# A change to a kernel

A Trainium2 kernel in raw Bass. Each change is traced through the code before it is run; then its result is given, and at the end why.

## The inputs

From the reference program:

~~~python
D_MODEL = 1024
BATCH = 1
SEQ = 512
DEPTH = 1
CONV_W = D_MODEL // 2
N_HEADS = 8
HEAD_DIM = (D_MODEL - CONV_W) // N_HEADS
ATTN_W = N_HEADS * HEAD_DIM
IN_COLS = 3 * CONV_W + 3 * ATTN_W
CONV_K = 3
D_FF = 2816
PLE_DIM = 256
DILATED_PAIRS = ((128, 1), (512, 4), (2048, 16))
BLOCK = 128
EPS = 1e-6
MIX_WIDTH = D_MODEL
A_HEADS = 4
A_DV = MIX_WIDTH // 2 // A_HEADS
A_DK = A_DV // 2
B_HEADS = 4
B_DV = MIX_WIDTH // 2 // B_HEADS
B_DK = B_DV // 2
A_QK = A_HEADS * A_DK
A_V = A_HEADS * A_DV
B_QK = B_HEADS * B_DK
B_V = B_HEADS * B_DV
GLA_RANK = 16
GLA_GATE_TEMP = 16.0
CONV_W_2 = 3
CHUNK = 64
IN_WIDTHS = (2 * A_QK, A_V, A_V, 4 * A_HEADS, B_QK, B_QK, B_V, B_V, 2 * GLA_RANK)
IN_COLS_2 = 2 * A_QK + A_V + A_V + 4 * A_HEADS + B_QK + B_QK + B_V + B_V + 2 * GLA_RANK
_drawn_inputs = setup_inputs
def setup_inputs(seed=0):
    out = dict(first_inputs(seed))
    for name, value in second_inputs(seed + 1).items():
        if name != "x":
            out[name + "_2"] = value
    return out
def setup_inputs(seed=0):
    import zlib
    import numpy as np
    out = dict(_drawn_inputs(seed))
    spreads = {}
    factors = {'conv_b': 7.12,
     'ffn_conv_b': 8.0,
     'g_ple': 6.096,
     'mlstm_conv_b_2': 4.954,
     'mlstm_norm_2': 3.201,
     'gla_b_2': 34.865,
     'ffn_conv_b_2': 6.084,
     'gla_norm_2': 5.644}
    for name, (base, spread) in spreads.items():
        noise = np.random.default_rng([zlib.crc32(name.encode()), seed]).standard_normal(out[name].shape)
        drawn = base * np.exp(spread * noise) if base else spread * noise
        out[name] = __import__('jax').numpy.asarray(drawn.astype(out[name].dtype))
    for name, factor in factors.items():
        out[name] = (out[name] * factor).astype(out[name].dtype)
    return out
~~~

## The kernel

This version passes the check below. Parts that the changes do not touch are left out, as marked.

~~~python
from contextlib import ExitStack
import concourse.bass as bass
from concourse import mybir
F32 = mybir.dt.float32
F32R = mybir.dt.float32r
ALU = mybir.AluOpType
ACT = mybir.ActivationFunctionType
P = 128
T = 512
NT = T // P
D = 1024
DK = D // P
# ... lines 13 to 21 left out
NS = 6
# ... lines 23 to 42 left out
UNITS = {}
def _unit_table():
    at = 0
    for name, n in (("qk", 8), ("v", 4), ("conv", 12), ("wo", 8), ("ffn", 2 * FC), ("down", 32),
# ... lines 47 to 49 left out
        UNITS[name] = (at, n)
# ... lines 51 to 58 left out
def build(nc, dram, out):
    ctx = ExitStack()
    with ctx:
# ... lines 62 to 76 left out
        AH = put("AH", [P, DK, T], F32R)
        AL = put("AL", [P, DK, T], F32R)
        WL_at = base[0]
        RAW = put("RAW", [P, NS, UW], F32)
        WL = put("WL", [P, NS, UW], F32R, WL_at)
        WH = put("WH", [P, NS, UW], F32R)
        TMP_at = base[0]
        TMP = put("TMP", [P, 4, T], F32)
# ... lines 85 to 87 left out
        RS = put("RS", [P, T], F32)
# ... lines 89 to 136 left out
        MIX = put("MIX", [P, DK, T], F32, S_at + 32 * KB)
        MIX2 = put("MIX2", [P, DK, T], F32, A_at)
        PS = ctx.enter_context(nc.psum_tensor("PS", [P, 8, T], F32))
        CUMP = PS[:, 2:4, :]
        pb = [PS[:, i, :] for i in range(8)]
        def sem(name):
            return ctx.enter_context(nc.semaphore(name))
        def prm(name, i=0, rows=slice(0, P)):
            return PRM[rows, PCOLS[name] + i:PCOLS[name] + i + 1]
        def at(t, i, j=0, per=1):
            return t[:, per * i + j, :]
        def prm_at(name, off, i, per, j):
            c = PCOLS[name] + off + j + per * i
            return PRM[:, c:c + 1]
        def ge(eng, s, v, more=0):
            if isinstance(s, Stage):
                s, more = s.sem, more + s.base
            eng.wait_ge(s, v + more)
        def wait(eng, s, i, per, v):
            if per * i + v > 0:
                ge(eng, s, per * i + v)
        CG = COL[:, 0:128].rearrange("p (t g r) -> p t g r", t=NT, g=4)
        BSS, MSS, DN, NRM = COL[:, 128:144], COL[:, 144:160], COL[:, 164:172], COL[:, 172:204]
        LOGS = (TMP[:, 0:2, :], AQ[:])
        MINS = (TMP[:, 2:4, :], AK[:])
        DIST = ((TMP[:, 2:4, :], AO[:, 0:2, :]), (TMP[:, 2:4, :], KQT[:, 0, :, :]))
        def level(l):
            return LVB[:, l, :, :] if l < 2 else LVS[:, l - 2, :, :]
        ROW = tuple(ROWS[0:8, i, :] for i in range(4))
        MROWS = (PAD[0:8, 1, 0:T], SQ[0:8, 0, :])
        EPS_C, EPS64_C, ONE_C = prm("eps", 0), prm("eps", 1), prm("eps", 2)
        s_raw = [sem(f"s_raw{i}") for i in range(NS)]
        s_hi = sem("s_hi")
        s_split = sem("s_split")
        s_used = sem("s_used")
        s_xin = [sem(f"s_xin{i}") for i in range(4)]
        s_prm = sem("s_prm")
        s_cst = sem("s_cst")
        s_bt = sem("s_bt")
        s_out = sem("s_out")
        s_pad = sem("s_pad")
        s_vc = sem("s_vc")
        s_ac = sem("s_ac")
        ALL = ("mix", "ffn", "ple", "mix2", "post", "ffn2", "fpost")
        SPLIT = tuple(n for n in ALL if n not in ("post", "fpost"))
        def stages(w, names, per):
            s = sem(f"s_{w}")
            return {n: Stage(s, per * i) for i, n in enumerate(names)}
        s_x = stages("x", ("ffn", "ple", "mix2", "ffn2", "fpost"), DK)
        s_gh, s_gl = stages("gh", SPLIT, DK), stages("gl", SPLIT, DK)
        s_sq, s_acc = stages("sq", ALL, DK), stages("acc", ALL, DK)
        s_ms, s_sd, s_rs = stages("ms", ALL, 1), stages("sd", ALL, 1), stages("rs", ALL, 1)
        s_z, s_zsq, s_hms, s_hsd, s_qk = (sem(f"s_{w}") for w in ("z", "zsq", "hms", "hsd", "qk"))
        s_v, s_rc, s_rcd = sem("s_v"), sem("s_rc"), sem("s_rcd")
        s_cuf, s_cx, s_c0, s_yc, s_ycsq, s_ycacc, s_ycms, s_ycsd, s_yn, s_yl = (
            sem(f"s_{w}") for w in ("cuf", "cx", "c0", "yc", "ycsq", "ycacc", "ycms", "ycsd", "yn", "yl"))
        s_s, s_sc, s_nm, s_e, s_pt, s_ptc, s_pv, s_ya, s_yss, s_yan, s_yt, s_yh = (
            sem(f"s_{w}") for w in ("s", "sc", "nm", "e", "pt", "ptc", "pv", "ya", "yss", "yan", "yt", "yh"))
        s_ynh = sem("s_ynh")
        FS = {"ffn": {}, "ffn2": {}}
        for w in ("pad", "t1", "ta", "t3", "act", "up", "h", "sh", "sl"):
            s_chunk = sem(f"s_ffn_{w}")
            FS["ffn"][w], FS["ffn2"][w] = Stage(s_chunk, 0), Stage(s_chunk, FC)
        s_pin, s_ph, s_pl, s_pgt, s_sg, s_pm, s_ppj, s_pp = (
            sem(f"s_{w}") for w in ("pin", "ph", "pl", "pgt", "sg", "pm", "ppj", "pp"))
        s_gr = sem("s_gr")
        s_gx = sem("s_gx")
        s_gm = sem("s_gm")
        s_kqc, s_xgc = sem("s_kqc"), sem("s_xgc")
        s_brr, s_bsr, s_ym, s_yg = sem("s_brr"), sem("s_bsr"), sem("s_ym"), sem("s_yg")
        s_ysr = sem("s_ysr")
        s_num = sem("s_num")
# ... lines 209 to 214 stand in the diff
        PBANK = (2, 3, 7, 1)
        s_mix, s_mix2, s_bcc = sem("s_mix"), sem("s_mix2"), sem("s_bcc")
        (s_sel, s_row, s_rw8, s_gabs, s_stk, s_stt, s_cols, s_dup, s_msk, s_gpr, s_lax, s_la, s_xg, s_lm) = (
            sem(f"s_{w}") for w in ("sel", "row", "rw8", "gabs", "stk", "stt", "cols", "dup", "msk", "gpr", "lax",
                                      "la", "xg", "lm"))
        s_vb, s_aof, s_dd, s_ee, s_lv, s_gs, s_gb, s_sad, s_sao, s_go, s_oc, s_ybq = (
            sem(f"s_{w}") for w in ("vb", "aof", "dd", "ee", "lv", "gs", "gb", "sad", "sao", "go", "oc", "ybq"))
        s_apad, s_a1, s_a3, s_aqk, s_br, s_va, s_zero = (
            sem(f"s_{w}") for w in ("apad", "a1", "a3", "aqk", "br", "va", "zero"))
        s_bc, s_ms2, s_ad, s_w, s_sw, s_mo, s_hb, s_hf, s_hst, s_gn, s_y2t, s_y2h, s_y2l = (
            sem(f"s_{w}") for w in ("bc", "ms2", "ad", "w", "sw", "mo", "hb", "hf", "hst", "gn", "y2t",
                                      "y2h", "y2l"))
        block = ctx.enter_context(nc.Block())
        def width_of(u):
            for name in ("down", "down2"):
                first = UNITS[name][0]
                if first <= u < first + 32:
                    return DOWN_TILES[(u - first) % 4] * P
            return UW
        @block.sync
        def _(sp):
            def load_x(k):
                sp.dma_start(X[:, k:k + 2, :], dram["x"][:, k:k + 2, :]).then_inc(s_xin[k // 2], 16)
            load_x(0)
            sp.dma_start(PRM[:], dram["params"]).then_inc(s_prm, 16)
            for u in range(NU):
                slot, width = u % NS, width_of(u)
# ... lines 242 to 252 stand in the diff
                sp.dma_start(out[:, k, :], X[:, k, :]).then_inc(s_out, 16)
            sp.wait_ge(s_out, 16 * DK)
        @block.gpsimd
        def _(pool):
            def split(u):
                slot, width = u % NS, width_of(u)
                if u >= NS:
                    pool.wait_ge(s_used, u - NS + 1)
                pool.wait_ge(s_raw[slot], 16 * (u // NS + 1))
                nc.gpsimd.tensor_scalar(WH[:, slot, 0:width], RAW[:, slot, 0:width], 1.0, 1.0, ALU.mult, ALU.mult
                                        ).then_inc(s_hi, 1)
                pool.wait_ge(s_hi, u + 1)
                nc.gpsimd.tensor_tensor(WL[:, slot, 0:width], RAW[:, slot, 0:width],
                                        WH[:, slot, 0:width].bitcast(F32), ALU.subtract).then_inc(s_split, 1)
# ... lines 267 to 273 stand in the diff
                                        ).then_inc(s_yan, 1)
            split_range(UNITS["wo"][0] + NS, UNITS["br"][0] + 2)
            pool.wait_ge(s_bsr, 1)
            for h in range(H2):
                y = YB[:, h, :].rearrange("p (i c) -> p i c", i=NT)
                r = BSS[:, NT * h:NT * h + NT].rearrange("p (i o) -> p i o", o=1).to_broadcast([P, NT, DV])
                nc.gpsimd.tensor_tensor(y, y, r, ALU.mult).then_inc(s_ybr, 1)
            split_range(UNITS["br"][0] + 2, UNITS["wo2"][0] + NS)
            for m in range(H2):
                pool.wait_ge(s_y2h, m + 1)
                nc.gpsimd.tensor_tensor(YL[:, H2 + m, :], BR[:, m, :], YH[:, H2 + m, :].bitcast(F32),
                                        ALU.subtract).then_inc(s_y2p, 1)
            split_range(UNITS["wo2"][0] + NS, UNITS["ffn2"][0] + NS)
            def over_rms(n, mix, done, tiles):
                ge(pool, s_rs[n], 1)
                pool.wait_ge(done, DK)
                for m in tiles:
                    nc.gpsimd.tensor_tensor(mix[:, m, :], mix[:, m, :], RS[:], ALU.mult).then_inc(s_mn, 1)
            split_range(UNITS["ffn2"][0] + NS, NU)
            over_rms("fpost", MIX2, s_mix2, range(OWN, DK))
        @block.tensor
        def _(pe):
            def mm3(o, lh, ll, rh, rl, start, stop):
                nc.tensor.matmul(o, lh, rh, start=start, stop=False)
                nc.tensor.matmul(o, lh, rl, start=False, stop=False)
                return nc.tensor.matmul(o, ll, rh, start=False, stop=stop)
            def ready(u):
                pe.wait_ge(s_split, u + 1)
            def col_tiles(u, slots, tiles, o, hi, lo, each=None, start=True, stop=True):
                s = u % NS
                for n, k in zip(slots, tiles):
                    if each is not None:
                        ge(pe, each, k + 1)
                    c = tokens(n)
                    ins = mm3(o, WH[:, s, c], WL[:, s, c], hi[:, k, :], lo[:, k, :],
                              start and n == slots[0], stop and n == slots[-1])
                return ins
            def col_unit(u, o, hi, lo, each=None):
                return col_tiles(u, range(DK), range(DK), o, hi, lo, each)
            def side_by_side(u0, banks, hi, lo, each, before):
                for n in range(len(banks)):
                    ready(u0 + n)
                for k in range(DK):
                    if k in before:
                        before[k]()
                    ge(pe, each, k + 1)
                    for n, b in enumerate(banks):
                        s = (u0 + n) % NS
                        ins = mm3(pb[b], WH[:, s, tokens(k)], WL[:, s, tokens(k)], hi[:, k, :], lo[:, k, :],
                                  k == 0, k == DK - 1)
                        if k == DK - 1:
                            ins.then_inc(s_used, 1)
            def row_unit(u, n, hi, lo, banks=4, each=None):
                s = u % NS
                if each is not None:
                    ge(pe, each, 2 * n + 2)
                for t in range(NT):
                    for kk in range(2):
                        k = 2 * n + kk
                        c = slice(kk * T, (kk + 1) * T)
                        ins = mm3(pb[banks + t], hi[:, k, tokens(t)], lo[:, k, tokens(t)], WH[:, s, c], WL[:, s, c],
                                  k == 0, k == DK - 1)
                return ins
            def statistic(n, with_columns=False, bank=6):
                ge(pe, s_acc[n], DK)
                ins = nc.tensor.matmul(pb[bank], INVD, ACC[:], start=True, stop=True)
                if with_columns:
                    for t in range(NT):
                        ins = nc.tensor.matmul(pb[bank + 1][:, t:t + 1], ACC[:, tokens(t)], INVD[:, 0:1],
                                               start=True, stop=True)
                ins.then_inc(s_ms[n].sem, 1)
            pe.wait_ge(s_cst, 16)
            u0 = UNITS["qk"][0]
            def head_sums(u):
                pe.wait_ge(s_zsq, u + 1)
                if u >= 2:
                    pe.wait_ge(s_hsd, u - 1)
                nc.tensor.matmul(pb[2 + u % 2], BONE, TMP[:, 2 + u % 2, :], start=True, stop=True
# ... lines 352 to 373 stand in the diff
                w, hp, ht = (i + 1) * P, (h % 2) * HD, h // 2
                if n == 0:
                    pe.wait_ge(s_qk, 8)
                    pe.wait_ge(s_hsd, 8)
                if n >= 2:
                    pe.wait_ge(s_sc, n - 1)
                nc.tensor.matmul(pb[2 + n % 2][:, 0:w], QT[hp:hp + HD, ht, tokens(i)], KT[hp:hp + HD, ht, 0:w],
                                 start=True, stop=True).then_inc(s_s, 1)
            def turn_step(n):
                i = NT - 1 - n // H1
                pe.wait_ge(s_e, n + 1)
                if n == 0:
                    pe.wait_ge(s_v, NT)
                if n >= 2:
                    pe.wait_ge(s_ptc, n - 1)
                for j in range(i + 1):
                    ins = nc.tensor.transpose(pb[4 + n % 2][:, tokens(j)], SC[:, n % 2, tokens(j)], IDENT)
                ins.then_inc(s_pt, 1)
            def value_step(n):
                i, h = NT - 1 - n // H1, n % H1
                pe.wait_ge(s_ptc, n + 1)
                if n >= 2:
                    pe.wait_ge(s_ya, n - 1)
                for j in range(i + 1):
                    ins = nc.tensor.matmul(pb[6 + n % 2][:, 0:HD], PT[:, n % 2, tokens(j)],
                                           V[:, j, h * HD:(h + 1) * HD], start=(j == 0), stop=(j == i))
                ins.then_inc(s_pv, 1)
            for n in range(steps + 2):
                if n < steps:
                    score_step(n)
                    for t in range(3 * n, 3 * n + 3):
                        cu, k = divmod(t, DK)
                        u = UNITS["conv"][0] + cu
                        if k == 0:
                            ready(u)
                            if cu == 0:
                                pe.wait_ge(s_z, 8)
                            if cu >= 2:
                                pe.wait_ge(s_cuf, cu - 1)
                        ins = mm3(pb[cu % 2], WH[:, u % NS, tokens(k)], WL[:, u % NS, tokens(k)],
                                  AH[:, k, :], AL[:, k, :], k == 0, k == DK - 1)
                        if k == DK - 1:
                            ins.then_inc(s_used, 1)
                if 1 <= n <= steps:
                    turn_step(n - 1)
                if n >= 2:
                    value_step(n - 2)
            pe.wait_ge(s_ycacc, CK)
            pe.wait_ge(s_cuf, 12)
            nc.tensor.matmul(pb[0], INVD, ACC[:], start=True, stop=True).then_inc(s_ycms, 1)
            def turn_attention():
                pe.wait_ge(s_ptc, steps)
                pe.wait_ge(s_ya, steps)
                for i in range(NT):
                    pe.wait_ge(s_yan, i + 1)
                    for b in range(CK):
                        ins = nc.tensor.transpose(pb[4 + b][:, tokens(i)], YA[:, i, tokens(b)], IDENT)
                ins.then_inc(s_yt, 1)
            pe.wait_ge(s_ycsd, 1)
            pe.wait_ge(s_sc, steps)
            side_by_side(UNITS["wo"][0], range(WB), YH, YL, s_yl, {CK: turn_attention})
            for m in range(WB, DK):
                ready(UNITS["wo"][0] + m)
                ge(pe, s_x["ffn"], m - WB + 1)
                col_unit(UNITS["wo"][0] + m, pb[m % WB], YH, YL).then_inc(s_used, 1)
            def ffn(f, norm, down, free):
                S, u0 = FS[f], UNITS[f][0]
                def chunk(c, each=None):
                    for w, s in enumerate((S["pad"], S["up"])):
                        u = u0 + 2 * c + w
                        ready(u)
                        wait(pe, s, 0, 1, c - FB + 1)
                        col_unit(u, pb[2 * (c % FB) + w], AH, AL, each).then_inc(s_used, 1)
                        if each is not None and w == 0:
                            statistic(norm)
                if f == "ffn2":
                    pe.wait_ge(s_mix, DK)
                    side_by_side(u0, range(4), AH, AL, s_gl[norm], {DK - 1: lambda: statistic(norm)})
                else:
                    ge(pe, s_x["ffn"], DK - 2)
                    chunk(0, s_gl[norm])
# ... lines 455 to 457 left out
                u0 = UNITS[down][0]
                def down_tile(m):
                    k0 = 0
                    wait(pe, free, 0, 1, m - 1)
                    for q, nt in enumerate(DOWN_TILES):
                        u = u0 + 4 * m + q
                        ready(u)
                        if q == 3 and m == 0:
                            ge(pe, S["sl"], FC)
# ... lines 467 to 470 left out
                ge(pe, S["sl"], FC - 1)
# ... lines 472 to 487 left out
            for m in range(DK):
# ... lines 489 to 494 left out
                col_unit(u, pb[m % 2], AH, AL, s_gl["ple"] if m == 0 else None).then_inc(s_used, 1)
            def key_query_unit(name, n, bank):
                u = UNITS[name][0] + n
                ready(u)
                col_unit(u, pb[bank], GH, GL).then_inc(s_used, 1)
# ... lines 500 to 508 left out
            ge(pe, s_sd["ple"], 1)
            for n in range(2):
                value_unit("bva", n, n, s_gl["mix2"])
# ... lines 512 to 514 left out
            col_unit(u, pb[1], GH, GL, s_gl["mix2"]).then_inc(s_used, 1)
# ... lines 516 to 520 left out
            ge(pe, s_sd["mix2"], 1)
# ... lines 522 to 587 left out
            for m in range(4):
# ... lines 589 to 592 left out
                col_unit(u, pb[4 + m % 2], GH, GL).then_inc(s_used, 1)
# ... lines 594 to 658 left out
                src = YB[:, n, :] if n < H2 else YM[:, n - H2, :]
                for i in range(NT):
                    ins = nc.tensor.transpose(pb[TBANK[n]][:, tokens(i)], src[:, tokens(i)], IDENT)
                ins.then_inc(s_y2t, 1)
            stabilisers(0)
            for n in range(NT * H2 + 1):
                if n < NT * H2:
                    lstm_scores(n)
                if n < 3 * H2:
                    output_gate(n)
                    if n % NT == 1:
                        stabilisers(n // NT + 1)
                elif n == 3 * H2 + 1:
                    pe.wait_ge(s_brr, H2)
                    pe.wait_ge(s_bcc, 2 * H2)
                    for m in range(3):
                        turn_output(m)
                elif n == 3 * H2 + 2:
                    turn_output(3)
                elif n == 3 * H2 + 3:
                    for m in range(4, 7):
                        turn_output(m)
                if n:
                    lstm_mix(n - 1)
            pe.wait_ge(s_sw, 2 * NT * H2)
            pe.wait_ge(s_y2l, 2)
            u0 = UNITS["wo2"][0]
            order = (4, 5, 6, 7, 0, 1, 2, 3)
            for n in range(WB):
                ready(u0 + n)
            for q, k in enumerate(order):
                if q == 5:
                    pe.wait_ge(s_num, H2)
                    turn_output(7)
                if k >= H2:
                    pe.wait_ge(s_y2p, k - H2 + 1)
                else:
                    pe.wait_ge(s_y2l, k + 1)
                for n in range(WB):
                    s = (u0 + n) % NS
                    ins = mm3(pb[n], WH[:, s, tokens(k)], WL[:, s, tokens(k)], YH[:, k, :], YL[:, k, :],
                              q == 0, q == DK - 1)
                    if q == DK - 1:
                        ins.then_inc(s_used, 1)
            for m in range(WB, DK):
                ready(u0 + m)
                pe.wait_ge(s_mix, m - WB + 1)
                col_unit(u0 + m, pb[m % WB], YH, YL).then_inc(s_used, 1)
            statistic("post")
            ge(pe, s_sd["post"], 1)
            ffn("ffn2", "ffn2", "down2", s_mix2)
            statistic("fpost")
        @block.scalar
        def _(act):
            n_ac = [0]
            def link(ins):
                n_ac[0] += 1
                ins.then_inc(s_ac, 1)
                act.wait_ge(s_ac, n_ac[0])
            A = nc.scalar.activation
            def norm_tile(n, gain, i, per, j, hi, x=None, split=True):
                src = at(X, i, j, per) if x is None else x
                if split:
                    wait(act, s_x[n], i, per, j + 1)
                    A(at(hi, i, j, per), src, ACT.Copy, scale=prm_at(gain, 0, i, per, j)).then_inc(s_gh[n].sem, 1)
                wait(act, s_acc[n], i, per, j - 1)
                A(SQ[:, j % 2, :], src, ACT.Square).then_inc(s_sq[n].sem, 1)
            def norm_root(n, bank=6):
                ge(act, s_ms[n], 1)
                A(RS[:], pb[bank], ACT.Sqrt, bias=EPS_C).then_inc(s_sd[n].sem, 1)
            act.wait_ge(s_prm, 16)
            for k in range(DK):
# ... lines 731 to 736 stand in the diff
            norm_root("mix")
            A(RC, pb[7][:, 0:NT], ACT.Sqrt, bias=EPS_C).then_inc(s_rcd, 1)
            def head_root(u):
                act.wait_ge(s_hms, u + 1)
                q = u < CK
                A(SC[:, u % 2, :], pb[2 + u % 2], ACT.Sqrt, bias=EPS64_C if q else EPS_C,
                  scale=1.0 if q else 1.0 / HD).then_inc(s_hsd, 1)
            for u in range(8):
                act.wait_ge(s_z, u + 1)
                if u >= 2:
                    act.wait_ge(s_hms, u - 1)
                A(TMP[:, 2 + u % 2, :], TMP[:, u % 2, :], ACT.Square).then_inc(s_zsq, 1)
                if u >= 1:
                    if u >= 3:
                        act.wait_ge(s_qk, u - 2)
                    head_root(u - 1)
            act.wait_ge(s_qk, 6)
            head_root(7)
            act.wait_ge(s_rc, 1)
            act.wait_ge(s_used, UNITS["v"][0] + 4)
            for t in range(NT):
                A(V[:, t, :], pb[4 + t], ACT.Copy, scale=RC[:, t:t + 1]).then_inc(s_v, 1)
            def conv_first(j):
                act.wait_ge(s_cx, j + 1)
                if j == 0:
                    act.wait_ge(s_qk, 8)
                    act.wait_ge(s_hms, 8)
                if j >= 1:
                    act.wait_ge(s_yc, j)
                A(TMP[:, 2, :], PAD[:, 0, 0:T], ACT.Identity, bias=prm("cb", j), scale=prm("cw", j)
                  ).then_inc(s_c0, 1)
            def conv_square(j):
                act.wait_ge(s_yc, j + 1)
                if j == 0:
                    ge(act, s_ms["mix"], 1)
                if j >= 2:
                    act.wait_ge(s_ycacc, j - 1)
                A(SQ[:, j % 2, :], YC[:, j, :], ACT.Square).then_inc(s_ycsq, 1)
            def attention_square(i):
                act.wait_ge(s_ya, H1 * (NT - i))
                A(TMP[:, 3, :], YA[:, i, :], ACT.Square, accum_out=YS[:, i:i + 1]).then_inc(s_yss, 1)
                act.wait_ge(s_yss, NT - i)
            steps = NT * H1
            for n in range(steps + 1):
                if n < steps:
                    w = (NT - n // H1) * P
                    act.wait_ge(s_nm, n + 1)
                    A(SC[:, n % 2, 0:w], SC[:, n % 2, 0:w], ACT.Exp, bias=NM[:, n:n + 1],
                      accum_out=DEN[:, n:n + 1]).then_inc(s_e, 1)
                if n >= 1:
                    m = n - 1
                    w = (NT - m // H1) * P
                    act.wait_ge(s_pt, m + 1)
                    if m >= 2:
                        act.wait_ge(s_pv, m - 1)
                    A(PT[:, m % 2, 0:w], pb[4 + m % 2][:, 0:w], ACT.Copy).then_inc(s_ptc, 1)
                if n % H1 == 4 and n > H1:
                    attention_square(NT - n // H1)
                if n % 8 == 6:
                    conv_first(n // 8)
                if n % 8 == 1 and n > 8:
                    conv_square(n // 8 - 1)
            conv_square(3)
            attention_square(0)
            link(A(YS, YS, ACT.Sqrt, bias=EPS_C, scale=1.0 / CW))
            act.wait_ge(s_ycms, 1)
            A(TMP[:, 3, :], pb[0], ACT.Sqrt, bias=EPS_C, scale=float(D) / CW).then_inc(s_ycsd, 1)
            for j in range(CK):
                act.wait_ge(s_yn, j + 1)
                A(YH[:, j, :], SC[:, j % 2, :], ACT.Copy).then_inc(s_ynh, 1)
            act.wait_ge(s_yt, 1)
            act.wait_ge(s_yl, CK)
# ... lines 809 to 813 left out
            x_tiles("ffn", "g_ffn", AH)
            def ffn(f, norm, func, down):
                S = FS[f]
                norm_root(norm)
                def chunk(i, j):
                    wait(act, S["pad"], i, 2, j + 1)
                    wait(act, S["h"], i, 2, j - 1)
                    A(TMP[:, j, :], PAD[:, j, 0:T], ACT.Identity, bias=prm_at("fcb" + sfx, 0, i, 2, j),
                      scale=prm_at("fcw" + sfx, 0, i, 2, j)).then_inc(S["t1"].sem, 1)
                    wait(act, S["t3"], i, 2, j + 1)
                    A(TMP[:, j, :], TMP[:, j, :], func).then_inc(S["act"].sem, 1)
                    wait(act, S["h"], i, 2, j + 1)
                    A(at(SH, i, j, 2), TMP[:, 2 + j, :], ACT.Copy).then_inc(S["sh"].sem, 1)
# ... lines 827 to 829 left out
                u0 = UNITS[down][0]
                if f == "ffn":
                    ge(act, S["sl"], FC)
# ... lines 833 to 836 left out
                def tile(i, j):
                    if f == "ffn":
                        norm_tile("ple", "g_ple", i, 2, j, AH)
                    else:
                        wait(act, s_used, i, 8, u0 + 4 * (j + 1))
# ... lines 842 to 856 left out
            for m in range(DK + 2):
                if m < DK:
                    act.wait_ge(s_pgt, m + 1)
                    A(SG[:, m, :], TMP[:, m % 2, :], ACT.Sigmoid).then_inc(s_sg, 1)
# ... lines 861 to 946 left out
            for l in range(NL):
                decay_step(1, l)
                for m in taps.get(l, ()):
# ... lines 950 to 981 left out
            def scaled_states(h):
                act.wait_ge(s_hb, h + 1)
                for i in range(NT):
                    m = NT + i
                    ins = A(TMP[:, h % 2, tokens(i)], NUM[:, m, 0:DV], ACT.Copy, scale=DN[:, m:m + 1])
# ... lines 987 to 991 left out
                    if j == 0:
                        act.wait_ge(s_bcc, 2 * h + 2)
                    for d in range(2):
                        c = CG[:, j, d, h + H2 * d:h + H2 * d + 1]
                        act.wait_ge(s_ad, 2 * n + d + 1)
                        off = slice((j + 1) * P, T) if d == 0 else slice(0, j * P)
                        if off.stop > off.start:
                            A(WT[:, n % 2, d, off], STAB[h % 2][:, d, off], ACT.Exp, bias=c)
                        A(WT[:, n % 2, d, tokens(j)], WT[:, n % 2, d, tokens(j)], ACT.Exp).then_inc(s_w, 1)
                    if j == 2 and h < H2 - 1:
                        stabilisers_copied(h + 1)
                if n and n % NT == 0:
                    h = n // NT - 1
                    act.wait_ge(s_mo, n)
                    if h:
                        act.wait_ge(s_hf, h)
                    for b, c in ((0, 3), (1, 3), (2, 2)):
                        ins = A(NUM[:, 3 * b:3 * b + c, :].rearrange("p q c -> p (q c)"),
                                PS[:, 4 + b, 0:c * (DV + 1)], ACT.Copy)
                    ins.then_inc(s_num, 1)
                if n % NT == 1 and n > 1:
                    scaled_states(n // NT - 1)
                if n == 3 * H2 + 1:
                    act.wait_ge(s_brr, H2)
                    for m in range(H2):
                        A(BR[:, m, :], BR[:, m, :], ACT.Silu).then_inc(s_br, 1)
                    act.wait_ge(s_ybq, 2)
                    A(MSS[:, 0:3 * NT], MSS[:, 0:3 * NT], ACT.Sqrt, bias=EPS_C, scale=1.0 / DV).then_inc(s_gn, 1)
                if n == 3 * H2 + 2:
                    high_gated(range(0, 3))
                if n == 3 * H2 + 3:
                    high_gated(range(3, 4))
                    high_turned(range(0, 3))
            scaled_states(H2 - 1)
            act.wait_ge(s_ybq, 3)
            A(MSS[:, 3 * NT:], MSS[:, 3 * NT:], ACT.Sqrt, bias=EPS_C, scale=1.0 / DV).then_inc(s_gn, 1)
            high_turned(range(3, 4))
            for m in range(DK):
                act.wait_ge(s_used, UNITS["wo2"][0] + m + 1)
                norm_tile("post", None, m // 2, 2, m % 2, None, x=pb[m % WB], split=False)
                A(MIX[:, m, :], pb[m % WB], ACT.Copy, scale=prm("post2", m)).then_inc(s_mix, 1)
            norm_root("post")
            x_tiles("ffn2", "fpre2", AH)
            ffn("ffn2", "ffn2", ACT.Gelu_apprx_tanh, "down2")
            norm_root("fpost")
        @block.vector
        def _(dve):
            V_ = nc.vector
            n_vc = [0]
            def link(ins):
                n_vc[0] += 1
                ins.then_inc(s_vc, 1)
                dve.wait_ge(s_vc, n_vc[0])
            def low(n, gain, i, per, j, hi, lo):
                wait(dve, s_gh[n], i, per, j + 1)
                V_.scalar_tensor_tensor(at(lo, i, j, per), at(X, i, j, per), prm_at(gain, 0, i, per, j),
                                        at(hi, i, j, per).bitcast(F32), ALU.mult, ALU.subtract
                                        ).then_inc(s_gl[n].sem, 1)
            def add_square(n, i, per, j):
                wait(dve, s_sq[n], i, per, j + 1)
                if i == 0 and j == 0:
                    V_.tensor_copy(ACC[:], SQ[:, 0, :]).then_inc(s_acc[n].sem, 1)
                else:
                    wait(dve, s_acc[n], i, per, j)
                    V_.tensor_tensor(ACC[:], ACC[:], SQ[:, j % 2, :], ALU.add).then_inc(s_acc[n].sem, 1)
            def norm_reciprocal(n, columns=0):
                ge(dve, s_sd[n], 1)
                V_.reciprocal(RS[:], RS[:]).then_inc(s_rs[n].sem, 1)
                ge(dve, s_rs[n], 1)
                if columns:
                    dve.wait_ge(s_rcd, columns)
                    V_.reciprocal(RC, RC).then_inc(s_rc, 1)
            link(V_.memset(PAD[:], 0.0))
# ... lines 1065 to 1070 stand in the diff
            def normed(u):
                dve.wait_ge(s_hsd, u + 1)
                r = SC[:, u % 2, :]
                link(V_.reciprocal(r, r))
                V_.scalar_tensor_tensor((QT if u < CK else KT)[:, u % CK, :], TMP[:, u % 2, :],
                                        prm("qg" if u < CK else "kg"), r, ALU.mult, ALU.mult).then_inc(s_qk, 1)
            for u in range(8):
                dve.wait_ge(s_used, gq + u + 1)
                if u >= 2:
# ... lines 1080 to 1086 stand in the diff
            def conv_c(j):
                dve.wait_ge(s_used, uc + 3 * j + 1)
                V_.tensor_tensor(TMP[:, 0, :], pb[(3 * j) % 2], RS[:], ALU.mult).then_inc(s_cuf, 1)
            def conv_x(j):
                dve.wait_ge(s_used, uc + 3 * j + 2)
                V_.tensor_tensor(TMP[:, 1, :], pb[(3 * j + 1) % 2], RS[:], ALU.mult).then_inc(s_cuf, 1)
                dve.wait_ge(s_cuf, 3 * j + 2)
                V_.tensor_tensor(PAD[:, 0, 2:T + 2], TMP[:, 0, :], TMP[:, 1, :], ALU.mult).then_inc(s_cx, 1)
            def conv_b(j):
                dve.wait_ge(s_c0, j + 1)
                t = TMP[:, 2, :]
                link(V_.scalar_tensor_tensor(t, PAD[:, 0, 1:T + 1], prm("cw", CK + j), t, ALU.mult, ALU.add))
                link(V_.scalar_tensor_tensor(t, PAD[:, 0, 2:T + 2], prm("cw", 2 * CK + j), t, ALU.mult, ALU.add))
                dve.wait_ge(s_used, uc + 3 * j + 3)
                V_.tensor_tensor(t, t, pb[(3 * j + 2) % 2], ALU.mult).then_inc(s_cuf, 1)
                dve.wait_ge(s_cuf, 3 * j + 3)
                V_.tensor_tensor(YC[:, j, :], t, RS[:], ALU.mult).then_inc(s_yc, 1)
            def conv_sum(j):
                dve.wait_ge(s_ycsq, j + 1)
                if j == 0:
                    V_.tensor_copy(ACC[:], SQ[:, 0, :]).then_inc(s_ycacc, 1)
                else:
                    dve.wait_ge(s_ycacc, j)
                    V_.tensor_tensor(ACC[:], ACC[:], SQ[:, j % 2, :], ALU.add).then_inc(s_ycacc, 1)
            def attention_out(n):
                i, h = NT - 1 - n // H1, n % H1
                dve.wait_ge(s_e, n + 1)
                link(V_.reciprocal(RD[:, n:n + 1], DEN[:, n:n + 1]))
                dve.wait_ge(s_pv, n + 1)
                V_.tensor_scalar(YA[:, i, h * HD:(h + 1) * HD], pb[6 + n % 2][:, 0:HD], RD[:, n:n + 1], None,
                                 ALU.mult).then_inc(s_ya, 1)
            dve.wait_ge(s_bt, 16)
            steps = NT * H1
            for n in range(steps + 3):
                if n < steps:
                    i, h = NT - 1 - n // H1, n % H1
                    w = (i + 1) * P
                    dve.wait_ge(s_s, n + 1)
                    if n >= 2:
                        dve.wait_ge(s_pt, n - 1)
                    V_.tensor_tensor_reduce(SC[:, n % 2, 0:w], pb[2 + n % 2][:, 0:w], BT[:, h, T - w:T], 1.0, -3e38,
                                            ALU.add, ALU.max, MX[:, n:n + 1]).then_inc(s_sc, 1)
                    dve.wait_ge(s_sc, n + 1)
                    V_.tensor_scalar(NM[:, n:n + 1], MX[:, n:n + 1], -1.0, None, ALU.mult).then_inc(s_nm, 1)
                if n >= 3:
                    attention_out(n - 3)
                j, r = divmod(n, 8)
                if r == 3 and j < CK:
                    if j:
                        dve.wait_ge(s_yc, j)
                    conv_c(j)
                if r == 5 and j < CK:
                    conv_x(j)
                if r == 0 and 1 <= j:
                    conv_b(j - 1)
                if r == 2 and 1 <= j:
                    conv_sum(j - 1)
            dve.wait_ge(s_ac, 1)
            V_.reciprocal(YS, YS).then_inc(s_ysr, 1)
            dve.wait_ge(s_ycsd, 1)
            link(V_.reciprocal(TMP[:, 3, :], TMP[:, 3, :]))
            for j in range(CK):
                if j >= 2:
                    dve.wait_ge(s_yl, j - 1)
                V_.scalar_tensor_tensor(SC[:, j % 2, :], YC[:, j, :], prm("g_oc", j), TMP[:, 3, :],
                                        ALU.mult, ALU.mult).then_inc(s_yn, 1)
                dve.wait_ge(s_ynh, j + 1)
                dve.wait_ge(s_yn, j + 1)
                V_.tensor_tensor(YL[:, j, :], SC[:, j % 2, :], YH[:, j, :].bitcast(F32), ALU.subtract
                                 ).then_inc(s_yl, 1)
            for b in range(CK):
                dve.wait_ge(s_yh, b + 1)
                V_.scalar_tensor_tensor(YL[:, CK + b, :], pb[4 + b], prm("g_oa", b),
                                        YH[:, CK + b, :].bitcast(F32), ALU.mult, ALU.subtract).then_inc(s_yl, 1)
            for m in range(DK):
                dve.wait_ge(s_used, UNITS["wo"][0] + m + 1)
                V_.tensor_tensor(X[:, m, :], X[:, m, :], pb[m % WB], ALU.add).then_inc(s_x["ffn"].sem, 1)
                if m:
                    low("ffn", "g_ffn", (m - 1) // 2, 2, (m - 1) % 2, AH, AL)
                    add_square("ffn", (m - 1) // 2, 2, (m - 1) % 2)
            add_square("ffn", 3, 2, 1)
            low("ffn", "g_ffn", 3, 2, 1, AH, AL)
            def ffn(f, norm, down):
                S, u0 = FS[f], UNITS[f][0]
                sfx, o = ("", 2) if f == "ffn" else ("2", 1)
                norm_reciprocal(norm)
                def up(i, j):
                    wait(dve, s_used, i, 4, u0 + 2 * j + 2)
                    wait(dve, S["sl"], i, 2, j - 1)
                    V_.tensor_tensor(TMP[:, 2 + j, :], pb[2 * ((2 * i + j) % FB) + 1], RS[:], ALU.mult).then_inc(S["up"].sem, 1)
                def chunk(i, j):
                    wait(dve, s_used, i, 4, u0 + 2 * j + 1)
                    wait(dve, S["t3"], i, 2, j - 1)
                    V_.tensor_tensor(PAD[:, j, o:o + T], pb[2 * ((2 * i + j) % FB)], RS[:], ALU.mult).then_inc(S["pad"].sem, 1)
# ... lines 1181 to 1184 left out
                    t = TMP[:, j, :]
# ... lines 1186 to 1194 left out
                    V_.tensor_tensor(TMP[:, 2 + j, :], TMP[:, j, :], TMP[:, 2 + j, :], ALU.mult
                                     ).then_inc(S["h"].sem, 1)
                    wait(dve, S["sh"], i, 2, j + 1)
                    V_.tensor_tensor(at(SL, i, j, 2), TMP[:, 2 + j, :], at(SH, i, j, 2).bitcast(F32),
# ... lines 1199 to 1201 left out
                u0 = UNITS[down][0]
# ... lines 1203 to 1207 left out
                def tile(i, j):
                    if f == "ffn":
                        wait(dve, s_used, i, 8, u0 + 4 * (j + 1))
                        V_.tensor_tensor(at(X, i, j, 2), at(X, i, j, 2), pb[4 + j], ALU.add
                                         ).then_inc(s_x["ple"].sem, 1)
                        low("ple", "g_ple", i, 2, j, AH, AL)
# ... lines 1214 to 1224 left out
            for m in range(DK + 2):
                if m < DK:
# ... lines 1227 to 1229 left out
                    V_.tensor_tensor(TMP[:, m % 2, :], pb[m % 2], RS[:], ALU.mult).then_inc(s_pgt, 1)
# ... lines 1231 to 1242 left out
            V_.tensor_tensor(SQ[:, 0, :], pb[1], RS[:], ALU.mult).then_inc(s_row, 1)
# ... lines 1244 to 1261 left out
            def key_projected(name, n):
                dve.wait_ge(s_used, UNITS[name][0] + n + 1)
                V_.tensor_tensor(pb[0], pb[0], RS[:], ALU.mult).then_inc(s_dup, 1)
            def query_projected(name, n):
                dve.wait_ge(s_used, UNITS[name][0] + n + 1)
                V_.scalar_tensor_tensor(pb[1], pb[1], 0.125, RS[:], ALU.mult, ALU.mult).then_inc(s_dup, 1)
# ... lines 1268 to 1313 left out
            def conv_tile(m):
# ... lines 1315 to 1317 left out
                V_.tensor_tensor(PAD[:, 0, 1:T + 1], pb[4 + m % 2], RS[:], ALU.mult).then_inc(s_apad, 1)
# ... lines 1319 to 1325 left out
            masked = TMP[:, 0:2, 0:7 * HD]
# ... lines 1327 to 1358 left out
            for l in range(NL):
# ... lines 1360 to 1362 left out
                for m in tiles.get(l, ()):
# ... lines 1364 to 1380 left out
            for h in range(H2):
                ins = head_squares(YB, h, BSS, TMP[:, 2, :])
# ... lines 1383 to 1418 left out
            def state_sum(h):
                dve.wait_ge(s_hst, h + 1)
                for i in range(NT):
                    ins = V_.scalar_tensor_tensor(YM[:, h, tokens(i)], NUM[:, i, 0:DV], DN[:, i:i + 1],
                                                  TMP[:, h % 2, tokens(i)], ALU.mult, ALU.add)
                ins.then_inc(s_hf, 1)
                dve.wait_ge(s_hf, h + 1)
                ins = head_squares(YM, h, MSS, TMP[:, h % 2, :])
                if h >= 2:
                    ins.then_inc(s_ybq, 1)
            def gate_read(m):
                dve.wait_ge(s_used, UNITS["br"][0] + m + 1)
                V_.tensor_tensor(BR[:, m, :], pb[7], RS[:], ALU.mult).then_inc(s_brr, 1)
# ... lines 1432 to 1472 left out
            for m in range(DK):
                dve.wait_ge(s_mix, m + 1)
                link(V_.tensor_tensor(MIX[:, m, :], MIX[:, m, :], RS[:], ALU.mult))
                V_.tensor_tensor(X[:, m, :], X[:, m, :], MIX[:, m, :], ALU.add).then_inc(s_x["ffn2"].sem, 1)
                if m:
                    low("ffn2", "fpre2", (m - 1) // 2, 2, (m - 1) % 2, AH, AL)
                    add_square("ffn2", (m - 1) // 2, 2, (m - 1) % 2)
            add_square("ffn2", 3, 2, 1)
            low("ffn2", "fpre2", 3, 2, 1, AH, AL)
# ... lines 1482 to 1484 left out
            for m in range(DK):
                if m < OWN:
                    link(V_.tensor_tensor(MIX2[:, m, :], MIX2[:, m, :], RS[:], ALU.mult))
# ... lines 1488 to 1590 left out
~~~

## The check

Each version is built for the chip and then run in the instruction-level simulator with its race detector on. The run must end, and the outputs must be finite and agree with the reference within bounds. A version can fail by a data race, a semaphore race, a deadlock, NaN or inf, wrong values, a read of memory that it has not written, or a refusal by the build. The simulator fills memory that was never written with NaN and refuses most reads of bytes that still belong to an earlier tile.

## Change 1, to the kernel above

~~~diff
--- before.py
+++ after.py
@@ -209,6 +209,7 @@
         s_ybr = sem("s_ybr")
         s_y2p = sem("s_y2p")
         STAB = (TMP[:, 2:4, :], STB)
+        ZB = (0, 1, 4, 5)
         TBANK = (7, 0, 1, 7, 0, 1, 7, 4)
         s_mn = sem("s_mn")
         OWN = 3
@@ -242,11 +243,12 @@
                 if u >= NS:
                     sp.wait_ge(s_used, u - NS + 1)
                 sp.dma_start(RAW[:, slot, 0:width], dram["w"][u, :, 0:width]).then_inc(s_raw[slot], 16)
-                if u < 3:
-                    load_x(2 * u + 2)
                 if u == 0:
+                    for k in range(2, DK, 2):
+                        load_x(k)
+                if u == 1:
                     sp.dma_start(CST[:], dram["consts"]).then_inc(s_cst, 16)
-                if u == 3:
+                if u == NS:
                     sp.dma_start(BT[:], dram["bias"]).then_inc(s_bt, 16)
             for k in range(DK):
                 ge(sp, s_x["fpost"], k + 1)
@@ -267,7 +269,9 @@
             def split_range(first, end):
                 for u in range(first, end):
                     split(u)
-            split_range(0, UNITS["wo"][0] + NS)
+            split_range(0, 2)
+            ge(pool, s_acc["mix"], DK)
+            split_range(2, UNITS["wo"][0] + NS)
             pool.wait_ge(s_ysr, 1)
             for i in range(NT):
                 nc.gpsimd.tensor_tensor(YA[:, i, :], YA[:, i, :], YS[:, i:i + 1].to_broadcast([P, CW]), ALU.mult
@@ -352,22 +356,24 @@
                                  ).then_inc(s_hms, 1)
             for u in range(8):
                 ready(u0 + u)
-                if u >= 2:
-                    pe.wait_ge(s_z, u - 1)
-                col_unit(u0 + u, pb[u % 2], AH, AL, s_gl["mix"] if u == 0 else None).then_inc(s_used, 1)
-                if u == 0:
+                if u >= 4:
+                    pe.wait_ge(s_z, u - 3)
+                col_unit(u0 + u, pb[ZB[u % 4]], AH, AL, s_gl["mix"] if u == 0 else None).then_inc(s_used, 1)
+                if u == 1:
                     statistic("mix", True)
-                if u >= 1:
-                    head_sums(u - 1)
+                if u >= 3:
+                    head_sums(u - 3)
             for n in range(4):
                 u = UNITS["v"][0] + n
                 ready(u)
                 if n == 0:
                     ge(pe, s_sd["mix"], 1)
                     pe.wait_ge(s_rcd, 1)
+                    pe.wait_ge(s_z, 8)
+                    head_sums(5)
                 row_unit(u, n, AH, AL).then_inc(s_used, 1)
-                if n == 0:
-                    head_sums(7)
+                if n < 2:
+                    head_sums(6 + n)
             steps = NT * H1
             def score_step(n):
                 i, h = NT - 1 - n // H1, n % H1
@@ -731,6 +737,7 @@
                 if k % 2 == 0:
                     act.wait_ge(s_xin[k // 2], 16)
                 A(AH[:, k, :], X[:, k, :], ACT.Copy, scale=prm("g_mix", k)).then_inc(s_gh["mix"].sem, 1)
+            for k in range(DK):
                 if k >= 2:
                     ge(act, s_acc["mix"], k - 1)
                 A(SQ[:, k % 2, :], X[:, k, :], ACT.Square).then_inc(s_sq["mix"].sem, 1)
@@ -1065,6 +1072,7 @@
             dve.wait_ge(s_prm, 16)
             for k in range(DK):
                 low("mix", "g_mix", k // 2, 2, k % 2, AH, AL)
+            for k in range(DK):
                 add_square("mix", k // 2, 2, k % 2)
             norm_reciprocal("mix", 1)
             gq = UNITS["qk"][0]
@@ -1080,7 +1088,7 @@
                     normed(u - 2)
                     dve.wait_ge(s_qk, u - 1)
                     dve.wait_ge(s_zsq, u - 1)
-                V_.tensor_tensor(TMP[:, u % 2, :], pb[u % 2], RS[:], ALU.mult).then_inc(s_z, 1)
+                V_.tensor_tensor(TMP[:, u % 2, :], pb[ZB[u % 4]], RS[:], ALU.mult).then_inc(s_z, 1)
             for u in (6, 7):
                 normed(u)
             uc = UNITS["conv"][0]
~~~

### Trace

1. Hunks in diff order.
   - New tuple `ZB = (0, 1, 4, 5)`: PSUM banks for the qk projections.
   - SP: all remaining x loads issue at `u == 0`, `CST` at `u == 1`, and `BT` at `u == NS` (6) instead of 3. Semaphores `s_xin`, `s_cst`, `s_bt`.
   - Pool: `split_range(0, 2)`, then `ge(pool, s_acc["mix"], DK)`, then the remaining splits from 2. Touches WH/WL, `s_hi`, `s_split`.
   - PE: qk unit u writes `pb[ZB[u % 4]]` and waits `s_z >= u - 3` from u = 4. `statistic("mix", True)` moves to u == 1. `head_sums(u - 3)` runs from u = 3. Before the first V unit come `s_z >= 8` and `head_sums(5)`. `head_sums(6 + n)` follows V units 0 and 1.
   - ACT: the AH copies form one loop, the squares a second.
   - DVE: the `low` calls form one loop, `add_square` a second.
   - DVE: the z product reads `pb[ZB[u % 4]]`.

2. SP loads. At u = 0, RAW slot 0 is followed by `load_x(2)`, `load_x(4)`, `load_x(6)`. With `load_x(0)` these fill `s_xin[0..3]`, one semaphore per pair. ACT waits 16 on `s_xin[k // 2]` at even k. `CST` lands after unit 1's load, and PE holds on `pe.wait_ge(s_cst, 16)` before anything else. Could `BT` at u = 6 come too late? SP first waits `s_used >= 1`, which qk unit 0 on PE supplies. Unit 0 needs no `BT`, and DVE waits `s_bt` only before the attention loop. No cycle here.

3. Pool gate. Splits 0 and 1 need only `s_raw`. Does `s_acc["mix"] >= 8` depend on a later split? The accumulator comes from ACT squares of X and DVE adds. ACT's second loop waits `s_acc["mix"] >= k - 1`. DVE's add k waits `s_sq >= k + 1` and its own previous `s_acc`. At k = 2, ACT needs one add, which needs only square 0. At k = 7 it needs six adds, which need squares 0..5. Neither side waits for PE or Pool, so the gate opens.

4. ACT and DVE split loops. DVE's `low` for tile k waits `s_gh["mix"] >= k + 1`, and ACT's first loop now supplies all eight before any square. DVE does not need a square during its `low` loop. X tiles 0..7 have all been waited on by ACT before the squares. This closes on the `s_xin` waits in the first loop.

5. PE start. Unit 0 goes to bank 0 and unit 1 to bank 1. The statistic then goes to bank 6, with columns in bank 7, after `s_acc["mix"] >= 8`. Units 0 and 1 wait for no `s_z`, so the DVE wait for `s_sd["mix"]` in `norm_reciprocal("mix", 1)` does not block them. `norm_root("mix")` reads bank 6 and the RC root reads bank 7. The qk units use 0, 1, 4, 5 and the head sums 2 and 3, so there is no overlap.

6. Bank reuse. Unit 4 returns to bank 0 after `s_z >= 1`, unit 7 to bank 5 after `s_z >= 4`. Each wait covers the DVE read of the same bank four units earlier. V unit 0 writes banks 4..7 after `s_z >= 8`, `s_sd["mix"]` and `s_rcd`. This orders all readers of those banks, provided the waits can be met.

7. First and middle trips of the three-engine ring. DVE at u waits `s_used`, then for u >= 2 runs `normed(u - 2)`, which waits `s_hsd >= u - 1`, and only then issues z product u, raising `s_z` to u + 1. ACT squares u after `s_z >= u + 1`, then runs `head_root(u - 1)`, which waits `s_hms >= u`.
   - z products 0 and 1 need no head root, so `s_z` = 2.
   - PE at u = 3 issues head sum 0, giving `s_hms` = 1. ACT trip 1 gives `s_hsd` = 1, so z product 2 runs and `s_z` = 3.
   - PE at u = 4 gives `s_hms` = 2. Root 1 gives `s_hsd` = 2, and z product 3 gives `s_z` = 4.
   - PE at u = 5, 6, 7 waits `s_z >= 2`, 3, 4, all reachable. It issues head sums 2, 3, 4, bringing `s_hms` to 5.

8. Do head sums 2 to 4 themselves go through? Head sum 4 waits `s_zsq >= 5` and `s_hsd >= 3`. Root 2 uses head sum 2, so `s_hsd` = 3. z product 4 follows `normed(2)`, and ACT square 4 waits `s_hms >= 3`, already 3 or more. `s_zsq` reaches 5, so head sum 4 completes. Then root 3 gives `s_hsd` = 4 and z product 5 gives `s_z` = 6. Root 4 uses head sum 4 and gives `s_hsd` = 5, then z product 6 gives `s_z` = 7.

9. Last trip. DVE at u = 7 first runs `normed(5)`, whose `dve.wait_ge(s_hsd, u + 1)` asks for 6. The sixth `s_hsd` increment is `head_root(5)` on ACT, which waits `s_hms >= 6`. The sixth `s_hms` increment is `head_sums(5)`. PE has left the qk loop with `s_hms` = 5 and, in the V loop at n = 0, meets `pe.wait_ge(s_z, 8)` directly before `head_sums(5)`. `s_z` stands at 7, and the eighth increment is z product 7, which sits behind `normed(5)`.

10. Can anything break this ring? `s_hms` is raised only in `head_sums`, `s_hsd` only in `head_root`, and `s_z` only by the z product. PE takes its stream in order, so head sum 5 cannot pass the wait in front of it. The cycle is PE (`s_z` 8) → DVE (`s_hsd` 6) → ACT (`s_hms` 6) → PE. The old code issued head sums 5 and 6 inside the qk loop with no such wait. Timing does not matter.

11. Remaining places. ACT squares 6 and 7: square 6 waits `s_hms >= 5`, satisfied, while trip 6's `head_root(5)` hangs as in step 9. The waits `s_sd["mix"]` and `s_rcd` on PE are met from step 5. Pool keeps splitting until its slots are full, then waits `s_used`. SP does the same. Neither adds a head sum.

12. Weighing. The accesses before the stall are ordered by steps 2 to 6, so no race or bad read precedes it. The wait of step 9 is unsatisfiable on every schedule: `s_z` stays at 7, `s_hms` at 5 and `s_hsd` at 5. The forecast is a deadlock at the entry to the V projection.

Verdict before the run: it deadlocks (chance of passing: 2 in 100).

### Result

The version deadlocked.

~~~text
DeadlockException: Deadlock detected!
simulate(): machine quiescent with 8 timeline(s) still parked — deadlock:
  Core 0: PE waits for DVE, DVE waits for ACT, ACT waits for PE.
  Core 0: PE is stuck at I-1976 (EventSemaphore, just before kernel.py:355): s_z (Sem128) is 7 and must be >= 8. DVE I-9434 (TensorTensor, kernel.py:1091) would add 1, but comes 3 instructions after I-9429, where DVE is stuck.
  Core 0: DVE is stuck at I-9429 (Reciprocal, kernel.py:1082): s_hsd (Sem131) is 5 and must be >= 6. ACT I-8233 (Activation, kernel.py:749) would add 1, but ACT is stuck at it; 2 more instructions would add to it.
  Core 0: ACT is stuck at I-8233 (Activation, kernel.py:749): s_hms (Sem130) is 5 and must be >= 6. PE I-1977 (Matmult, kernel.py:355) would add 1, but comes 1 instruction after I-1976, where PE is stuck; 2 more instructions would add to it.
  Core 0: SP is stuck at I-138 (DMACopy, kernel.py:245): s_used (Sem108) is 8 and must be >= 9. PE I-2001 (Matmult, kernel.py:303) would add 1, but comes 25 instructions after I-1976, where PE is stuck; 218 more instructions would add to it.
  Core 0: PL is stuck at I-648 (EventSemaphore, just before kernel.py:264): s_used (Sem108) is 8 and must be >= 9. PE I-2001 (Matmult, kernel.py:303) would add 1, but comes 25 instructions after I-1976, where PE is stuck; 218 more instructions would add to it.
~~~

## Trying a fix

Step 9 found this fault: the message's parked PE wait is `pe.wait_ge(s_z, 8)` at 7, with `s_hsd` at 5 and `s_hms` at 5 behind it. The repair must issue `head_sums(5)` before that wait, while keeping the wait ahead of `row_unit`, which reuses banks 4 and 5.

~~~diff
--- before.py
+++ after.py
@@ -370,6 +370,6 @@
                     ge(pe, s_sd["mix"], 1)
                     pe.wait_ge(s_rcd, 1)
+                    head_sums(5)
                     pe.wait_ge(s_z, 8)
-                    head_sums(5)
                 row_unit(u, n, AH, AL).then_inc(s_used, 1)
                 if n < 2:
~~~

Head sum 5 needs `s_zsq` 6 and `s_hsd` 4, both already reachable. It raises `s_hms` to 6, root 5 raises `s_hsd` to 6, and z product 7 raises `s_z` to 8. V unit 0 then runs, and head sums 6 and 7 find `s_zsq` 7 and 8. Head sum 5 writes bank 3 after root 3 has read it. The remaining risk is a later fault that the deadlock hid; the traced bank reuse shows none. Chance of passing: 91 in 100.

The patched version passed the check.

The pass confirms the cause and the order of the two lines, in the simulator only, as the patched version was not run on a chip. The patch cures the fault: `head_sums(5)` goes ahead of `pe.wait_ge(s_z, 8)`, and that wait still guards banks 4 and 5 before `row_unit`. It drops no line of the change and adds no wait. No run tested the hunks one by one.

## Why change 1 failed

The rule comes from the code: on one in-order stream, a wait may not precede the instruction that its own increment needs. Before the change, the qk loop issued head sums 0 to 6 and the V loop waited for no `s_z` count. The z products read only banks 0 and 1, so banks 4 to 7 needed no such guard. A chip would hang too: the Trainium skill's page on debugging hangs names unsatisfiable semaphore waits as a cause (not run).

The trace in hindsight. Step 9 decided it, and its counts agree with the message. Steps 7 and 8 showed that the ring runs until then, and the result bears this out, since PE reached the V loop. The doubts about the Pool gate in step 3 and the regrouped ACT and DVE loops in step 4 are settled for the simulator: the patched version keeps both and passes. Step 6 made its bank claim conditional on reachable waits, and step 9 found the unreachable one; once the two lines are exchanged, the claim holds. The word "only" in step 10 reaches over left-out lines, and the message bears it out: the increments that it still counts are one of `s_z`, three of `s_hsd` and three of `s_hms`, which are the z product, roots and head sums that the printed code has left. Step 2 is wrong in saying that `CST` lands after unit 1's load: it is only issued after it, and nothing orders the landing of the two DMAs. The wait on `s_cst` is what PE relies on, so the verdict does not change.

To carry over. When a software pipeline between engines is made deeper, recount at the loop's exit how many increments each remaining wait still needs, and check that none of them depends on an instruction queued behind that wait on the same engine.
